# A change to a kernel

A Trainium2 kernel in Tile. Each change is traced through the code before it is run; then its result is given, and at the end why.

## The inputs

From the reference program:

~~~python
D_MODEL = 2048
BATCH = 1
SEQ = 512
DEPTH = 2
CHUNK = 64
N_META = 16
D_A = D_MODEL // 2
CONV_WIDTH = 31
H_B = 8
DH_B = D_MODEL // (2 * H_B)
D_C = D_MODEL // 8
H_IDX = 16
D_IDX = 64
TOPK_MAX = 256
Q_BLOCK = 128
N_BUCKETS = 32
MAX_DISTANCE = 128
D_MIX_EVEN = D_A + H_B * DH_B
EVEN_SPLITS = (D_A, D_A, D_A, H_B * DH_B, D_C, H_B * DH_B, H_IDX * D_IDX, D_IDX, H_IDX)
P_EVEN = sum(EVEN_SPLITS)
H_C = 16
DK_C = D_MODEL // H_C
DV_C = D_MODEL // H_C
D_REC = H_C * DK_C
N_EVEN = (DEPTH + 1) // 2
N_ODD = DEPTH // 2
RMS_EPS = 1e-6
LN_EPS = 1e-5
NEG_INF = -1e30
kernel_name = 'chunk_causal_hybrid_conv_dsa_hgrn2'
_drawn_inputs = setup_inputs
def setup_inputs(seed: int = 0) -> dict:
    key = jax.random.key(seed)
    ks = jax.random.split(key, 20)
    nrm = lambda k, shape, s: jax.random.normal(k, shape, jnp.float32) * s
    return {
        'x': nrm(ks[0], (BATCH, SEQ, D_MODEL), 1.0),
        'meta_tokens': nrm(ks[1], (N_META, D_MODEL), 1.0),
        'norm_gain': 1.0 + nrm(ks[2], (DEPTH, D_MODEL), 0.02),
        'final_norm_gain': 1.0 + nrm(ks[3], (D_MODEL,), 0.02),
        'rel_bias_table': nrm(ks[4], (N_BUCKETS, H_B), 0.5),
        'w_in_even': nrm(ks[5], (N_EVEN, D_MODEL, P_EVEN), D_MODEL ** -0.5),
        'conv_w': nrm(ks[6], (N_EVEN, CONV_WIDTH, D_A), CONV_WIDTH ** -0.5),
        'conv_b': nrm(ks[7], (N_EVEN, D_A), 0.01),
        'conv_ln_gain': 1.0 + nrm(ks[8], (N_EVEN, D_A), 0.02),
        'conv_ln_bias': nrm(ks[9], (N_EVEN, D_A), 0.01),
        'kv_norm_gain': 1.0 + nrm(ks[10], (N_EVEN, D_C), 0.02),
        'w_uk': nrm(ks[11], (N_EVEN, H_B, D_C, DH_B), D_C ** -0.5),
        'w_uv': nrm(ks[12], (N_EVEN, H_B, D_C, DH_B), D_C ** -0.5),
        'w_out_even': nrm(ks[13], (N_EVEN, D_MIX_EVEN, D_MODEL), D_MIX_EVEN ** -0.5),
        'w_in_odd': nrm(ks[14], (N_ODD, D_MODEL, 4 * D_REC), D_MODEL ** -0.5),
        'lb_logits': nrm(ks[15], (DEPTH, D_REC), 0.1),
        'rec_norm_gain': 1.0 + nrm(ks[16], (N_ODD, D_REC), 0.02),
        'w_out_odd': nrm(ks[17], (N_ODD, D_REC, D_MODEL), D_REC ** -0.5),
    }
def setup_inputs(seed=0):
    import zlib
    import numpy as np
    out = dict(_drawn_inputs(seed))
    spreads = {}
    factors = {'norm_gain': 2.893,
     'final_norm_gain': 8.64,
     'conv_b': 8.0,
     'conv_ln_gain': 31.73,
     'conv_ln_bias': 58.231,
     'kv_norm_gain': 8.0,
     'lb_logits': 8.0,
     'rec_norm_gain': 25.773}
    for name, (base, spread) in spreads.items():
        noise = np.random.default_rng([zlib.crc32(name.encode()), seed]).standard_normal(out[name].shape)
        drawn = base * np.exp(spread * noise) if base else spread * noise
        out[name] = __import__('jax').numpy.asarray(drawn.astype(out[name].dtype))
    for name, factor in factors.items():
        out[name] = (out[name] * factor).astype(out[name].dtype)
    return out
~~~

## The kernel

This version passes the check below. Parts that the changes do not touch are left out, as marked.

~~~python
import math
from contextlib import ExitStack
import numpy as np
import concourse.bass as bass
import concourse.bass_isa as bass_isa
import concourse.tile as tile
from concourse import mybir
from concourse._compat import with_exitstack
F32 = mybir.dt.float32
F32R = mybir.dt.float32r
F16 = mybir.dt.float16
U8 = mybir.dt.uint8
I32 = mybir.dt.int32
BF16 = mybir.dt.bfloat16
AF = mybir.ActivationFunctionType
OP = mybir.AluOpType
AX = mybir.AxisListType.X
SEQ = 512
NM = 16
T = SEQ + NM
HT = T // 2
D = 2048
KT = D // 128
HB = 8
NB = 4
# ... lines 26 to 48 left out
V_LB = V_LG + 8
V_KV = V_LB + 8
# ... lines 51 to 54 left out
S_KW, S_QI, S_C, S_GLU, S_GQ, S_GA = 0, 3, 1, 11, 27, 43
S_OE = 51
S_FQV = 67
S_G = S_FQV + 48
S_OO = S_G + 16
NS = S_OO + 16
@with_exitstack
def trunk_kernel(ctx: ExitStack, tc: tile.TileContext, x: bass.AP, w: bass.AP, wukv: bass.AP,
# ... lines 63 to 65 left out
    V, S, G, P, Q = nc.vector, nc.scalar, nc.gpsimd, nc.tensor, nc.sync
    def band(level):
        return tc.high_priority(level * 1000000)
    WGT, EVAC, SIDE, CONV = 5, 4, 3, 2
    consts = ctx.enter_context(tc.tile_pool(name="consts", bufs=1, side="left"))
    wpool = ctx.enter_context(tc.tile_pool(name="wpool", bufs=3, side="left"))
# ... lines 72 to 94 left out
    ones_c = ones_of(1.0 / 256, "ones_c")
    ones_a = ones_of(1.0 / 1024, "ones_a")
    ones_h = cst([128, 128], F32R, "ones_h")
    S.activation(ones_h, ones_c, AF.Copy, scale=2.0)
    eps_r = cst([128, 1], F32, "eps_r")
# ... lines 100 to 110 left out
    def col(c):
        return vec[:, c:c + 1]
    EXP = float(2 ** 23)
    queued = {}
    def all_sum(out, src, op=None):
        queued["G"] = G.partition_all_reduce(out, src, channels=128, reduce_op=op or bass_isa.ReduceOp.add)
    def half_exponent(u, total):
        V.tensor_scalar(u, total.bitcast(I32), 24, 23, op0=OP.logical_shift_right, op1=OP.logical_shift_left)
    def scale_from(total, name, pool=consts):
# ... lines 120 to 123 left out
        back = pool.tile([128, 1], F32, name=name + "b", bufs=1)
# ... lines 125 to 128 left out
    with band(WGT + 1):
        for i, (at, n) in enumerate(((V_G0, 16), (V_G1, 16), (V_LG, 8), (V_LB, 8), (V_KV, 2), (V_RG, 16))):
# ... lines 131 to 133 left out
        V.tensor_tensor(vmax, vmax, vmax, op=OP.mult)
# ... lines 135 to 138 left out
        for i, at in enumerate((V_G0, V_G1)):
            V.tensor_scalar(gains[:, i, :], vec[:, at:at + 16], xscale[i][0], None, op0=OP.mult)
    stat = cst([128, 3, 16], F32, "stat")
    with band(WGT + 1):
        V.memset(stat, 0.0)
    with band(CONV):
        V.tensor_scalar(vec[:, V_CW:V_CB], vec[:, V_CW:V_CB], 0.5, None, op0=OP.mult)
    def load_raw(s, pieces=1):
        w32 = wpool.tile([128, 2048], F32, name="w32", bufs=3)
        n = 2048 // pieces
        for i in range(pieces):
            queued["Q"] = Q.dma_start(w32[:, i * n:(i + 1) * n], w[s, :, i * n:(i + 1) * n])
        return w32
    def square_sum(src, ss):
        junk = wpool.tile([128, 2048], BF16, name="junk", bufs=1)
        S.activation(junk[:, :src.shape[-1]], src, AF.Square, accum_out=ss)
    def scales(total, back):
        u = wpool.tile([128, 1], I32, name="u", bufs=4)
        half_exponent(u, total)
        sc = wpool.tile([128, 1], I32, name="sc", bufs=4)
        V.tensor_scalar(sc, u, -1.0, 204 * EXP, op0=OP.mult, op1=OP.add)
        inv = wpool.tile([128, 1], I32, name="inv", bufs=4)
        V.tensor_scalar(inv, u, back, None, op0=OP.add)
        return sc.bitcast(F32), inv.bitcast(F32)
    def split_weights(src, sc):
        hi = wpool.tile([128, 1024], F16, name="wh", bufs=5)
        lo = wpool.tile([128, 1024], F16, name="wl", bufs=5)
        queued["S"] = S.activation(hi, src, AF.Identity, scale=sc)
        V.scalar_tensor_tensor(lo, src, sc, hi, op0=OP.mult, op1=OP.subtract)
# ... lines 168 to 178 stand in the diff
            known = scales(total, back)
        sc, inv = known
        halves = [split_weights(w32[:, 1024 * n:1024 * (n + 1)], sc) for n in range(2)]
        return [h[0] for h in halves], [h[1] for h in halves], inv
    flow, clock, tasks = [], [0.0], []
    def at(us, job):
        tasks.append((us, len(tasks), job))
    def catch_up(last=False):
        tasks.sort(key=lambda v: v[:2])
        while tasks and (last or tasks[0][0] < clock[0]):
            us, _, job = tasks.pop(0)
# ... lines 190 to 192 left out
            tasks.sort(key=lambda v: v[:2])
    def bank():
# ... lines 195 to 208 stand in the diff
                    kt = half * 8 + k
                    xh, xl = X[kt]
                    ws = slice(k * 128, k * 128 + 128)
                    if xh.shape[-1] == SEQ:
                        sl = slice(0, SEQ)
                    P.matmul(o, hi[half][:, ws], xh[:, sl], start=n == 0 and k == 0, stop=False)
                    P.matmul(o, hi[half][:, ws], xl[:, sl], start=False, stop=False)
                    mm = P.matmul(o, lo[half][:, ws], xh[:, sl], start=False, stop=n == 1 and k == 7)
                    clock[0] += 3 * o.shape[-1] / 2350
                    flow.append((clock[0], mm))
        return parts, inv
    def raw_stripes(X, gain, todo):
        jobs = []
        for w32, m, ring in todo:
            ring = [r or bank for r in ring]
            parts = [(r(), sl) for r, sl in zip(ring, columns(True))]
            jobs.append((w32, m, [(p[:, :sl.stop - sl.start], sl) for p, sl in parts]))
            with band(WGT):
# ... lines 227 to 230 left out
        for k in range(KT):
            for w32, m, parts in jobs:
                for o, sl in parts:
                    queued["P"] = P.matmul(o[:m], w32[:, k * 128:k * 128 + m], X[k][:, sl],
                                           start=k == 0, stop=k == KT - 1)
        return [parts for w32, m, parts in jobs]
    def put(dst, parts, inv):
        o = T - dst.shape[-1]
        for p, sl in parts:
            S.activation(dst[:, sl.start - o:sl.stop - o], p[:dst.shape[0]], AF.Identity, scale=inv)
    def evac(dst, parts, rstd):
        o = T - dst.shape[-1]
        for p, sl in parts:
            V.tensor_tensor(dst[:, sl.start - o:sl.stop - o], p[:dst.shape[0]], rstd[:dst.shape[0], sl],
                            op=OP.mult)
    def split_rounded(pool, src):
        xh = pool.tile([128, T], F32R, name="ch", bufs=2)
        xl = pool.tile([128, T], F32R, name="cl", bufs=2)
        S.activation(xh, src, AF.Identity)
        V.tensor_tensor(xl, src, xh.bitcast(F32), op=OP.subtract)
# ... lines 251 to 257 stand in the diff
        pieces = []
        step = HT if n == T else n
        for o in range(0, n, step):
            p = (ring[len(pieces)] or ps1)()
            for j, s in enumerate(src):
                P.matmul(p[:, :step], ones, s[:, o:o + step], start=j == 0, stop=j == len(src) - 1)
            pieces.append((p[:, :step], slice(o, o + step)))
        return pieces
    def rstd_from(pieces, dst, eps, tmp=None):
        for p, sl in pieces:
            S.activation(dst[:, sl], p, AF.Ln, bias=eps)
            done = S.activation(dst[:, sl], dst[:, sl], AF.Exp, scale=-0.5)
            if tmp is not None:
                t = tmp[:, sl]
                S.activation(t, dst[:, sl], AF.Square)
                V.scalar_tensor_tensor(t, p, eps, t, op0=OP.add, op1=OP.mult)
                S.activation(t, t, AF.Identity, scale=-0.5, bias=c15)
                V.tensor_tensor(dst[:, sl], dst[:, sl], t, op=OP.mult)
        return done
    bdram = dram.tile([HB, 16, BL], F32, name="bdram")
    mbd = dram.tile([HB, 128, T], F32, name="mbd")
    h1d = dram.tile([KT, 128, T], F32, name="h1d")
# ... lines 280 to 286 left out
    def waves(first, sums, at=0):
        steps = [sum_steps(first + 2 * p, first + 2 * p + 1, d, at) for p, d in enumerate(sums)]
        return [t for h in range(len(sums) + 5) for p in range(len(sums)) if 0 <= h - p < 6 for t in steps[p][h - p]]
    def send(todo, n, name="G"):
        with band(CONV), behind(name):
            for _ in range(min(n, len(todo))):
                dst, src, add = todo.pop(0)
                G.dma_start(dst, src, accum_op=OP.add if add else OP.bypass)
    xp = ctx.enter_context(tc.tile_pool(name="xp", bufs=KT, side="left"))
    r1 = tc.tile_pool(name="r1", bufs=2, side="left")
    E = r1.__enter__()
    ev = ExitStack()
    epools = {"es": E, "ek": E}
    def et(shape, dt, name, bufs):
        return epools[EROLE.get(name, "es")].tile(shape, dt, name=name, bufs=bufs)
    for role in ("ec", "ei", "em"):
        epools[role] = ev.enter_context(tc.tile_pool(name=role, bufs=2, side="right"))
    def wide(dt=F32):
        return E.tile([128, 2 * T], dt, name="pa", bufs=4)
    X0 = []
    xin = []
    wc = []
    with band(WGT + 1):
        for k in range(KT):
# ... lines 311 to 318 left out
            if k in (3, 10):
                wc.append(load_raw(S_C + k // 10))
            xin.append(hin)
    sums = []
    with band(EVAC):
        for k in range(KT):
            if k in {0:("acc",2),6:("acc",2),11:("L",5)}:
                acc0 = et([128, T], F32, *{0:("acc",2),6:("acc",2),11:("L",5)}[k])
                sums.append(acc0)
                S.activation(acc0, xin[k], AF.Square)
            else:
                sq = et([128, T], F32, "sq", 3)
                S.activation(sq, xin[k], AF.Square)
                V.tensor_tensor(acc0, acc0, sq, op=OP.add)
    rstd0 = et([128, T], F32, "rstd", 1)
    with band(EVAC):
        queued["S"] = rstd_from(mean_bcast(ones_d, sums, None, ring=(pso, ps1)), rstd0, eps_r)
    with band(WGT):
        for k in range(KT):
# ... lines 338 to 343 stand in the diff
                       ap=[[BL - 8, nq // 8], [-1, 8], [1, ns]])
    def wk(t):
        return NM + 128 * (t + 1)
    kw = et([128, T], F32, "qh", 2)
    ps, cps = raw_stripes(xin, V_G0, [(wkw, 80, (None, None)), (wc[0], 128, (ps1, ps1))])
    cps = [cps] + raw_stripes(xin, V_G0, [(wc[1], 128, (None, ps1))])
    with band(EVAC):
        evac(kw[:80], ps, rstd0)
    wiT = et([128, NB, NM], F32, "wiT", 1)
    with band(SIDE):
        p = ps1()
        with behind("P"):
# ... lines 356 to 360 left out
        G.dma_start(ki[:64], kw[:64])
        G.dma_start(ki[64:], kw[:64])
        kih = epools["ei"].tile([128, T], F32R, name="kih", bufs=1)
        kil = epools["ei"].tile([128, T], F32R, name="kil", bufs=1)
        S.activation(kih, ki, AF.Identity)
        V.tensor_tensor(kil[:64], ki[:64], kih[:64].bitcast(F32), op=OP.subtract)
        V.tensor_tensor(kil[64:], ki[64:], ki[64:], op=OP.subtract)
    back0 = xscale[0][1]
    half0 = cst([128, 1], F32, "half0")
    V.tensor_scalar(half0, back0, -EXP, None, op0=OP.add)
    cn = []
    csq = []
    for j in range(2):
        c = et([128, T], F32, "gb", 2)
        with band(EVAC):
            evac(c, cps[j], rstd0)
        with band(SIDE):
            sq = et([128, T], F32, "sq", 3)
            S.activation(sq, c, AF.Square)
        cn.append(c)
        csq.append(sq)
    with band(SIDE):
        mf = et([128, T], F32, "z", 8)
        G.dma_start(mf[:, :len(LEVELS) * 64], lmask)
# ... lines 385 to 388 left out
        G.dma_start(rt, relt)
        for o in range(0, BL, 352):
            oh = et([128, T], F32, "z", 8)
            G.dma_start(oh[:32, :352], onehot[:, o:o + 352])
            brow = et([128, T], F32, "z", 8)
            p = ps1()
            P.matmul(p[:HB, :352], rt, oh[:32, :352], start=True, stop=True)
# ... lines 396 to 407 stand in the diff
            w32 = wpool.tile([128, 2048], F32, name="w32", bufs=3)[:, :1024]
            Q.dma_start(w32, wukv[pr])
            hi = E.tile([128, 1024], F32R, name="uh", bufs=1)
            lo = E.tile([128, 1024], F32R, name="ul", bufs=1)
            S.activation(hi, w32, AF.Copy)
            V.tensor_tensor(lo, w32, hi.bitcast(F32), op=OP.subtract)
            ss = wpool.tile([128, 1], F32, name="ss", bufs=4)
            square_sum(w32[:, 512:], ss)
            all_sum(stat[:, 2, pr:pr + 1], ss)
        Ks = []
        for hh in range(2):
            Kh = et([128, T], F32, "Kh", 3)
            for half in range(2):
# ... lines 421 to 423 left out
                for k in range(2):
                    ws = slice((2 * hh + k) * 128, (2 * hh + k + 1) * 128)
                    for a, b in ((hi, 0), (hi, 1), (lo, 0)):
                        P.matmul(p[:, :HT], a[:, ws], CX[k][b][:, sl], start=n == 0, stop=n == 5)
                        n += 1
                S.activation(Kh[:, sl], p[:, :HT], AF.Copy, scale=128.0 ** -0.5)
            Ks.append(Kh)
        Vs = [et([128, 5, 128], F32, "Vt", 3) for _ in range(2)]
        for Vh in Vs:
            G.memset(Vh[:, 0, :], 0.0)
        for i, (s0, ns) in enumerate(blocks):
            p = ps1()
            n = 0
            for k in range(2):
                ws = slice(512 + k * 256, 512 + (k + 1) * 256)
                for a, b in ((hi, 0), (hi, 1), (lo, 0)):
                    P.matmul(p[:ns, :256], CX[k][b][:, s0:s0 + ns], a[:, ws], start=n == 0, stop=n == 5)
                    n += 1
            for hh in range(2):
                S.activation(Vs[hh][:ns, i, :], p[:ns, hh * 128:(hh + 1) * 128], AF.Copy)
        return Ks, Vs
    M = []
    for t in range(NB):
        m = et([128, wk(t)], F32, f"mask{t}", 1)
        with band(SIDE):
            G.memset(m, 0.0)
# ... lines 450 to 458 stand in the diff
        lo, up = slice(0, 64), slice(64, 128)
        with band(EVAC):
            for q, hi, lw, hf, other in ((qa, qa, ql, lo, up), (qb, ql, qb, up, lo)):
# ... lines 462 to 468 stand in the diff
            qs = slice(128 * t, 128 * (t + 1))
            with band(SIDE):
                for s0, s1 in (((0, W),) if W <= 512 else ((0, HT), (HT, W))):
                    p = ps1()
                    se = max(s1, s0 + 256)
                    P.matmul(p[:, :se - s0], q[:, qs], kih[:, s0:se], start=True, stop=False)
                    P.matmul(p[:, :se - s0], q[:, qs], kil[:, s0:se], start=False, stop=True)
                    r = et([128, T], F32, "sq", 3)
                    S.activation(r[:, :s1 - s0], p[:, :s1 - s0], AF.Relu)
                    V.scalar_tensor_tensor(M[t][:, s0:s1], r[:, :s1 - s0], wiT[:, t, h:h + 1],
# ... lines 479 to 485 stand in the diff
                m8 = et([128, 8], F32, "m8", 2)
                V.max(m8, M[t])
                V.match_replace(M[t], m8, M[t], TAKEN)
            V.tensor_scalar(M[t], M[t], -2e38, NEG, op0=OP.is_gt, op1=OP.mult)
            queued["K"] = V.memset(M[t][:64, wk(t) - 64:], NEG)
    def select_later(t):
        at(clock[0] + 9.0 + 2.4 * t, lambda: select(t))
    Z = []
    def glu(i):
        ps, inv = stripe(S_GLU + 2 * i, X0, half0)
        g = et([128, T], F32, "gt", 3)
# ... lines 497 to 505 stand in the diff
            put(v, ps, inv)
            V.memset(u[:, :CW - 1], 0.0)
# ... lines 508 to 510 left out
        with band(CONV), behind("K"):
            V.tensor_scalar(z, u[:, :T], col(V_CW + i * CW), col(V_CB + i), op0=OP.mult, op1=OP.add)
            for j in range(1, CW):
                V.scalar_tensor_tensor(z, u[:, j:j + T], col(V_CW + i * CW + j), z, op0=OP.mult, op1=OP.add)
        Z.append(z)
    def gate(s, name, keep=None, known=None):
        ps, inv = stripe(s, X0, back0, keep=keep, known=known)
        catch_up()
        dst = et([128, T], F32, name, 2)
        a = et([128, T], F32, "gt", 3)
        with band(EVAC):
            put(a, ps, inv)
            S.activation(dst, a, AF.Tanh, scale=0.5)
            V.scalar_tensor_tensor(dst, dst, 1.0, a, op0=OP.add, op1=OP.mult)
        return dst
    MB = []
    def attend(h, qh, gb, Kh, Vt):
        state = {}
        base = clock[0]
        def softmax(t, nq, q0, W):
            e = et([128, T], F32, "L", 5)
# ... lines 532 to 539 stand in the diff
            for i, (s0, s1) in enumerate(parts):
                p = ps1()
                P.matmul(p[:nq, :s1 - s0], qh[:, q0:q0 + nq], Kh[:, s0:s1], start=True, stop=True)
# ... lines 543 to 546 left out
            S.activation(L[:nq, :W], L[:nq, :W], AF.Exp, bias=st[:nq, i:i + 1], scale=-1.0,
                         accum_out=st[:nq, 2:3])
            V.reciprocal(st[:nq, 3:4], st[:nq, 2:3])
            S.activation(L[:nq, :W], L[:nq, :W], AF.Identity, scale=st[:nq, 3:4])
            return L
        def rows(t):
            with band(SIDE):
# ... lines 554 to 557 left out
        def turn(t):
            L = state[t]
            with band(SIDE):
# ... lines 561 to 565 left out
                else:
                    for j in range(t + 1):
                        P.transpose(p[:, j * 128:(j + 1) * 128], L[:, NM + 128 * j:NM + 128 * (j + 1)], ident)
                    S.activation(pt[:, 1:t + 2, :], p[:, :128 * (t + 1)], AF.Copy)
# ... lines 570 to 573 left out
        def values(t):
            pt = state[t]
            with band(SIDE):
# ... lines 577 to 592 left out
                else:
                    MB.append(mb)
        for t in range(NB + 1):
            start = base + ((3.0, 8.0, 13.0, 20.0, 22.0)[t] if h == 0 else 3.0 + 3.6 * t)
            at(start, lambda t=t: rows(t))
            at(start + 6.0, lambda t=t: turn(t))
            at(start + 8.5, lambda t=t: values(t))
    def head(h):
        def both():
            with band(SIDE):
                kv.append(keys_values(h // 2))
# ... lines 604 to 613 stand in the diff
        attend(h, qh, gb, kv[-1][0][h % 2], kv[-1][1][h % 2])
    kv = []
    gas = cst([128, 24], F32, "gas")
    gaq = cst([128, 4, 10], I32, "gaq")
# ... lines 618 to 620 left out
    def foreseen(sl, src):
        with band(EVAC):
            V.tensor_reduce(gasum[:, sl], src, axis=AX, op=OP.add)
            all_sum(gasum[:, sl], gasum[:, sl])
            half_exponent(gaq[:, 0, sl], gasum[:, sl])
            V.tensor_scalar(gaq[:, 1, sl], gaq[:, 0, sl], -1.0, 204 * EXP, op0=OP.mult, op1=OP.add)
    def foresee():
        with band(CONV), behind("S"):
            while seen:
                square_sum(*seen.pop(0))
            if left:
                s, n = left.pop(0)
                raw = wide()[:, :1024]
                S.dma_start(raw, w[s, :, 1024 * n:1024 * (n + 1)])
                seen.append((raw, gas[:, 23 - len(left):24 - len(left)]))
# ... lines 636 to 643 stand in the diff
    def layer_norm():
        def mean():
            with band(CONV):
                zs = et([128, T], F32, "acc", 2)
                V.tensor_tensor(zs, Z[0], Z[1], op=OP.add)
# ... lines 649 to 656 stand in the diff
                    if i == 0:
                        S.activation(vs_, Z[i], AF.Square)
                    else:
                        sq = et([128, T], F32, "sq", 3)
                        S.activation(sq, Z[i], AF.Square)
                        V.tensor_tensor(vs_, vs_, sq, op=OP.add)
# ... lines 663 to 669 stand in the diff
        at(clock[0] + 14.0, lambda: kept.append(mean()))
        at(clock[0] + 32.0, lambda: spread(kept[0]))
    def mix_scale():
        with band(SIDE):
# ... lines 674 to 677 left out
            sq = [vmax[:, i:i + 1] for i in range(6)]
            V.tensor_scalar(c[3], sq[2], 2048.0, None, op0=OP.mult)
            V.scalar_tensor_tensor(c[3], sq[3], 2.0, c[3], op0=OP.mult, op1=OP.add)
            V.tensor_tensor(c[3], c[3], c[0], op=OP.mult)
            V.scalar_tensor_tensor(c[4], c[2], 256.0, sq[4], op0=OP.mult, op1=OP.mult)
            V.tensor_tensor(c[4], c[4], c[1], op=OP.mult)
            V.tensor_tensor(c[3], c[3], c[4], op=OP.add)
            V.scalar_tensor_tensor(c[5], c[3], 16 * 2049.0, sq[0], op0=OP.mult, op1=OP.mult)
# ... lines 686 to 689 left out
    later = waves(S_OE, esum, 1024)
# ... lines 691 to 734 left out
    def mixed_forms(i):
        x, z = XA[i], MA[i]
        with band(SIDE):
# ... lines 738 to 742 left out
            if not parts:
                last = xp.tile([128, 2, T], F16, name="x", bufs=KT).rearrange("p a b -> p (a b)")
# ... lines 745 to 778 left out
    up = tc.tile_pool(name="up", bufs=2, side="right", reuse_waits="tile")
    U = up.__enter__()
# ... lines 781 to 784 left out
    oss = r2p.tile([128, 16, 2], F32, name="oss", bufs=1)
    raws = []
    def early_load(s):
        for o in (0, 1024):
            raw = ht([128, 1024], F32, "gw", 2)
            S.dma_start(raw, w[s, :, o:o + 1024])
            raws.append(raw)
    H1 = []
    HIN = []
    def residual0(name="h1", bufs=12):
        hin = U.tile([128, T], F32, name=name, bufs=bufs)
        G.dma_start(hin, x[len(HIN)])
        HIN.append(hin)
    with band(EVAC), behind("B7"):
# ... lines 799 to 806 left out
    def half_load(src):
# ... lines 808 to 810 left out
        t = spare.pop()
        Q.dma_start(t, src)
        return t
    def product(p, ws, xs, start=True, stop=True, resume=True):
        hi, lo = ws
        for k in range(8):
            sl = slice(k * 128, k * 128 + 128)
            xh, xl = xs[k]
            for i, (wt, xt) in enumerate(((hi, xh), (hi, xl), (lo, xh))):
                P.matmul(p, wt[:, sl], xt, start=start and k == i == 0, stop=stop and k == 7 and i == 2,
                         skip_group_check=stop and not start and resume)
# ... lines 822 to 828 stand in the diff
            done = S.activation(acc1, HIN[n], AF.Square)
        else:
            sq = U.tile([128, T], F32, name="sq1", bufs=2)
            done = S.activation(sq, HIN[n], AF.Square)
            V.tensor_tensor(acc1, acc1, sq, op=OP.add)
        S.dma_start(h1d[n], HIN[n])
    def fourth(src):
        t = U.tile([128, 1024], F32, name="w4", bufs=4)
        Q.dma_start(t, src)
        return t
    def pair_begin(p):
        w11, w12, w22 = w[S_OE + 2 * p, :, 1024:], w[S_OE + 2 * p, :, :1024], w[S_OE + 2 * p + 1, :, :1024]
        with band(WGT):
# ... lines 842 to 848 left out
            else:
                w12, w22 = fourth(w12), fourth(w22)
                ss = wpool.tile([128, 4], F32, name="ss4", bufs=2)
                with behind("S"):
                    for i, v in enumerate((w11, s1, w12, w22)):
                        square_sum(v, ss[:, i:i + 1])
# ... lines 855 to 860 left out
    def pair_corner(p, raw, scale, ring):
        sc, inv, ninv = scale
        with band(WGT):
            w11, s1 = split_weights(raw[0], sc), split_weights(raw[1], sc)
        with band(EVAC), behind("G"):
            while len(HIN) < min(KT, 2 * p + 4):
                residual0()
        ha, hb = HIN[2 * p], HIN[2 * p + 1]
        a, b, c = [ring()[:, :HT] for _ in range(3)]
        product(a, w11, x11)
        with band(EVAC):
            c1 = U.tile([128, T], F32, name="sq1", bufs=2)[:, :HT]
            S.activation(c1, a, AF.Identity, scale=inv)
# ... lines 874 to 877 left out
        with band(EVAC):
            add(hb[:, t2], c, ninv)
        return a, b, c
    def pair_rest(p, raw, scale, banks, following):
        sc, inv, ninv = scale
        a, b, c = banks
        d = esum[p]
        ha, hb = HIN[2 * p], HIN[2 * p + 1]
        with band(WGT):
            vs = [half_load(v) if p < 2 or i in (0, 2, 3) else v
                  for i, v in enumerate((d[1], raw[2], d[2], d[3], raw[3]))]
            s2, w12, s3 = [split_weights(v, sc) for v in vs[:3]]
        nxt = pair_begin(following) if following < 8 else None
        with band(WGT):
            s4, w22 = [split_weights(v, sc) for v in vs[3:]]
        for bank_, wt, xs, first, dst, scl in ((b, s2, u2, True, ha[:, t2], ninv), (a, w12, x21, False, ha[:, t1], inv),
                                               (b, s3, z3, False, hb[:, t2], inv), (c, s4, x22, False, ha[:, t2], inv),
# ... lines 895 to 902 stand in the diff
        return nxt
    mback = mxq[2]
# ... lines 905 to 910 left out
    begun = [pair_begin(0), pair_begin(1)]
    banks = [pair_corner(p, *begun[p], (bank, ps1)[p]) for p in range(2)]
# ... lines 913 to 919 stand in the diff
        wfz, wv = load_raw(S_FQV), load_raw(S_FQV + 2)
    ps0 = raw_stripes(H1, V_G1, [(wfz, 128, (None, None))])
    ps0 += raw_stripes(H1, V_G1, [(wv, 128, (ps1, ps1))])
    with band(EVAC):
        with tc.issue_after(done.ins):
            S.preload_act_table_set("natural_log_exp_and_others")
        rstd_from(mean_bcast(ones_d, [acc1], None), rstd1, eps_r)
    X1 = []
    with band(WGT):
        for n in range(KT):
            t = U.tile([128, 1024], F32, name="w4", bufs=4)[:, :T]
            V.tensor_tensor(t, H1[n], rstd1, op=OP.mult)
            X1.append(split(xp.tile([128, 2, T], F16, name="x", bufs=KT), t, gains[:, 1, n:n + 1]))
# ... lines 933 to 937 left out
    with band(SIDE):
        l0, l1 = vec[:, V_LL0:V_LL0 + 16], vec[:, V_LL1:V_LL1 + 16]
        lmx = ht([128, 16], F32, "lmx")
        V.tensor_tensor(lmx, l0, l1, op=OP.max)
        loglb = ht([128, 16], F32, "loglb")
        log1m = ht([128, 16], F32, "log1m")
        V.tensor_tensor(loglb, l1, lmx, op=OP.subtract)
        V.tensor_tensor(log1m, l0, lmx, op=OP.subtract)
# ... lines 946 to 949 left out
        V.tensor_tensor(le0, le0, le1, op=OP.add)
        S.activation(le0, le0, AF.Ln)
        V.tensor_tensor(loglb, loglb, le0, op=OP.subtract)
        V.tensor_tensor(log1m, log1m, le0, op=OP.subtract)
# ... lines 954 to 969 left out
        S.activation(hi, src, AF.Copy, scale=scale)
        V.scalar_tensor_tensor(lo, src, scale, hi, op0=OP.mult, op1=OP.subtract)
    def pairs(out, kh, kl, qh, ql):
        P.matmul(out, kh, qh, start=True, stop=False)
        P.matmul(out, kh, ql, start=False, stop=False)
        return P.matmul(out, kl, qh, start=False, stop=True)
    def rec_head(h, fz, q, v):
# ... lines 977 to 979 left out
        S.activation(a, a, AF.Exp, scale=-1.0)
        S.activation(a, a, AF.Ln, bias=1.0)
        b = ht([128, T], F32, "tb", 2)
        V.scalar_tensor_tensor(b, fz, 0.0, a, op0=OP.max, op1=OP.add)
        k = ht([128, T], F32, "k", 2)
        S.activation(k, b, AF.Exp, scale=-1.0, bias=log1m[:, hc])
        V.scalar_tensor_tensor(a, fz, 0.0, a, op0=OP.min, op1=OP.subtract)
# ... lines 987 to 991 left out
        S.activation(sg, sg, AF.Exp, scale=-1.0)
        S.activation(sg, sg, AF.Ln, bias=1.0)
        S.activation(sg, sg, AF.Exp, scale=-1.0)
        V.tensor_tensor(q, q, sg, op=OP.mult)
# ... lines 996 to 1004 left out
        A = ht([128, NB, 128], F32, "A", 2)
        kb, fb = k[:, NM:], f[:, NM:]
        def parts(slot, m, kall, q0):
            kh, kl, qh, ql = cur
# ... lines 1009 to 1011 left out
        def products():
            kh, kl, qh, ql = cur
            p = ps1()
            def slot(i):
                for j in range(NB):
                    ks, qs = slice(128 * j, 128 * (j + 1)), slice(64 * j, 64 * (j + 1))
                    last = pairs(p[:, 256 * i + 64 * j:256 * i + 64 * (j + 1)], kh[:, i, ks], kl[:, i, ks],
# ... lines 1019 to 1081 left out
        sq = ht([128, SEQ], F32, "sg", 2)
# ... lines 1083 to 1085 left out
        sl = ht([128, SEQ], F32R, "sl", 1)
        V.tensor_tensor(sl, sq, sh.bitcast(F32), op=OP.subtract)
# ... lines 1088 to 1090 left out
        P.matmul(p, ones_h, sl, start=False, stop=True)
        rstd_from([(p, slice(0, SEQ))], rs, eps_r)
        V.tensor_tensor(on, o, rs, op=OP.mult)
        ON.append(on)
    todo = waves(S_OO, osum)
    for h in range(16):
# ... lines 1097 to 1103 left out
        for dst, i in ((fz, 0), (q, 1), (v, 2)):
            if h or i == 1:
                ps, inv = stripe(S_FQV + 3 * h + i, X1, back1, wide=i != 1)
# ... lines 1107 to 1132 left out
    with band(SIDE):
        for c in range(2):
            square_sum(raws.pop(0), gss[:, 15, c:c + 1])
        gsum = ht([128, 16], F32, "gsum")
        V.tensor_reduce(gsum, gss, axis=AX, op=OP.add)
        all_sum(gstat, gsum)
        gu = ht([128, 16], I32, "gu")
        half_exponent(gu, gstat)
        gsc = ht([128, 16], I32, "gsc")
        V.tensor_scalar(gsc, gu, -1.0, 204 * EXP, op0=OP.mult, op1=OP.add)
        ginv = ht([128, 16], I32, "ginv")
        V.tensor_scalar(ginv, gu, back1, None, op0=OP.add)
# ... lines 1145 to 1149 left out
        oscale, oback = scale_from(gs[:, 0:1], "mo")
        V.tensor_scalar(gs[:, 1:2], oscale, 0.5, None, op0=OP.mult)
    def group(i):
        xa, xb = ON[i], ON[8 + i]
        t1, t2 = slice(0, HS), slice(HS, SEQ)
        with band(SIDE):
# ... lines 1156 to 1158 left out
            V.tensor_tensor(xa[:, t2], xa[:, t2], xb[:, t2], op=OP.subtract)
            V.tensor_tensor(xb[:, t2], xb[:, t2], xa[:, t1], op=OP.add)
            V.tensor_tensor(xb[:, t1], xb[:, t1], xb[:, t2], op=OP.subtract)
# ... lines 1162 to 1168 stand in the diff
            V.tensor_reduce(oq[:, 0, sl], oss[:, 8 * c:8 * c + 8, :].rearrange("p (a b) c -> p a (b c)", b=2),
                            axis=AX, op=OP.add)
# ... lines 1171 to 1180 stand in the diff
            hc = slice(h, h + 1)
            ps, inv = stripe(S_G + h, X1, back1, wide=False, known=(gsc[:, hc], ginv[:, hc]))
            g = ht([128, T], F32, "ta", 2)
            th = ht([128, T], F32, "tb", 2)
            with band(EVAC):
                put(g[:, :SEQ], ps, inv)
                S.activation(th[:, :SEQ], g[:, :SEQ], AF.Tanh, scale=0.5)
                V.scalar_tensor_tensor(g[:, :SEQ], th[:, :SEQ], 1.0, g[:, :SEQ], op0=OP.add, op1=OP.mult)
# ... lines 1189 to 1204 stand in the diff
        h2 = H2[n]
        if n == 0:
            S.activation(acc2[:, sl], h2[:, sl], AF.Square)
            sq = None
        else:
            sq = ht([128, SEQ], F32, "q", 2)
            last = S.activation(sq[:, sl], h2[:, sl], AF.Square)
            if n < KT - 1:
                V.tensor_tensor(acc2[:, sl], acc2[:, sl], sq[:, sl], op=OP.add)
        S.activation(h2[:, sl], h2[:, sl], AF.Identity, scale=col(V_GF + n))
        return (sq, last) if n == KT - 1 else None
    def residual(n):
        H2[n] = xp.tile([128, SEQ], F32, name="x", bufs=KT)
        G.dma_start(H2[n], h1d[n, :, NM:])
    def pair_weights(p):
        sa, sb, d = S_OO + 2 * p, S_OO + 2 * p + 1, osum[p]
        with band(WGT):
            return [split_weights(half_load(v), osc[:, p:p + 1])
# ... lines 1223 to 1226 left out
    def pair_stripes(n):
        p = n // 2
        w11, s1, s2, w12, s3, s4, w22 = pair_weights(p)
        inv, ninv = oinv[:, p:p + 1], oninv[:, p:p + 1]
        with band(EVAC):
# ... lines 1232 to 1236 left out
        with band(EVAC):
            c1 = ht([128, T], F32, "ta", 2)[:, :HS]
            S.activation(c1, a, AF.Identity, scale=inv)
# ... lines 1240 to 1243 left out
        with band(EVAC):
            add(hb[:, t2], c, ninv)
        product(b, s2, u2)
        with band(EVAC):
            add(ha[:, t2], b, ninv)
        product(a, w12, x21, start=False)
        with band(EVAC):
            add(ha[:, t1], a, inv)
        product(b, s3, z3, start=False)
        with band(EVAC):
            add(hb[:, t2], b, inv)
        product(c, s4, x22, start=False)
        with band(EVAC):
# ... lines 1257 to 1259 left out
        with band(EVAC):
            add(hb[:, t1], b, inv)
# ... lines 1262 to 1267 stand in the diff
        W = {n: load(S_OO + n, oback, known=(osc[:, 7:8], oinv[:, 7:8])) for n in (KT - 2, KT - 1)}
    for c in range(2):
        tk = slice(c * HS, (c + 1) * HS)
        for n in (KT - 2, KT - 1):
            p = bank()[:, :HS]
            hi, lo, inv = W[n]
            for half in range(2):
                product(p, (hi[half], lo[half]), cut(MO[8 * half:8 * half + 8], tk), half == 0, half == 1, False)
            with band(EVAC):
                V.scalar_tensor_tensor(H2[n][:, tk], p, inv, H2[n][:, tk], op0=OP.mult, op1=OP.add)
                got = add_square(n, tk)
        with band(EVAC):
            sq, last = got
            if c == 0:
                with tc.issue_after(last.ins):
# ... lines 1283 to 1285 left out
            P.matmul(p, ones_d, sq[:, tk], start=False, stop=True)
            rs = ht([128, SEQ], F32, "rs", 1)
            S.activation(rs[:, tk], p, AF.Ln, bias=eps_r)
            rsp = ps1()[:, :HS]
            S.activation(rsp, rs[:, tk], AF.Exp, scale=-0.5)
        with band(EVAC if c else SIDE):
            at = 0
# ... lines 1293 to 1311 left out
def _layout(inputs):
# ... lines 1313 to 1318 left out
    at = 0
# ... lines 1320 to 1326 left out
    order = [("kw", 0)] + [("c", j) for j in range(2)] + [("qi", j) for j in range(8)]
# ... lines 1328 to 1364 left out
def kernel(**inputs):
# ... lines 1366 to 1371 left out
    for name in _ORDER:
        arrays[f"in_{name}_dram"] = lay[name]
        args.append(nc.dram_tensor(f"in_{name}_dram", lay[name].shape,
                                   mybir.dt.from_np(lay[name].dtype), kind="ExternalInput").ap())
    args.append(nc.dram_tensor("out_0_dram", (KT, 128, SEQ), F32, kind="ExternalOutput").ap())
# ... lines 1377 to 1381 left out
~~~

## The check

Each version is built for the chip and then run in the instruction-level simulator with its race detector on. The run must end, and the outputs must be finite and agree with the reference within bounds. A version can fail by a data race, a semaphore race, a deadlock, NaN or inf, wrong values, a read of memory that it has not written, or a refusal by the build. The simulator fills memory that was never written with NaN and refuses most reads of bytes that still belong to an earlier tile. Tile gives a tile its slot at its first write; tiles of one tag take their slots in the order in which the code first writes them, while other ready work may be reordered; a deadlock over slots is found when the kernel is built.

## Change 1, to the kernel above

~~~diff
--- before.py
+++ after.py
@@ -168,11 +168,11 @@
         return hi, lo
     def behind(name):
         return tc.issue_after(queued[name].ins) if name in queued else ExitStack()
-    def load(s, back, keep=None, known=None):
+    def load(s, back, keep=None, known=None, early="S"):
         w32 = load_raw(s)
         if known is None:
             ss = wpool.tile([128, 1], F32, name="ss", bufs=4)
-            with behind("S"):
+            with behind("S"), behind(early):
                 square_sum(w32, ss)
             total = wpool.tile([128, 1], F32, name="tot", bufs=4) if keep is None else keep
             all_sum(total, ss)
@@ -195,14 +195,15 @@
         return main_ps.tile([128, 512], F32, name="mps", bufs=3)
     def columns(wide):
         return (slice(0, HT), slice(HT, T)) if wide else (slice(NM, T),)
-    def stripe(s, X, back, wide=True, order=(0, 1), ring=None, keep=None, known=None):
+    def stripe(s, X, back, wide=True, order=(0, 1), ring=None, keep=None, known=None, early="S"):
         catch_up()
         cols = columns(wide)
         ring = [r or bank for r in ring or (None, None)]
         parts = [(r(), sl) for r, sl in zip(ring, cols)]
         parts = [(p[:, :sl.stop - sl.start], sl) for p, sl in parts]
-        with band(WGT):
-            hi, lo, inv = load(s, back, keep, known)
+        with band(WGT), behind("V"):
+            hi, lo, inv = load(s, back, keep, known, early)
+        queued.pop("V", None)
         for n, half in enumerate(order):
             for o, sl in parts:
                 for k in range(8):
@@ -251,7 +252,7 @@
         return xh, xl
     def split(pair, src, scale):
         xh, xl = pair[:, 0, :], pair[:, 1, :]
-        S.activation(xh, src, AF.Identity, scale=scale)
+        queued["A"] = S.activation(xh, src, AF.Identity, scale=scale)
         V.scalar_tensor_tensor(xl, src, scale, xh, op0=OP.mult, op1=OP.subtract)
         return xh, xl
     def mean_bcast(ones, src, tmp, n=T, ring=(None, None)):
@@ -338,6 +339,7 @@
             t = et([128, T], F32, "sq", 3)
             V.tensor_tensor(t, xin[k], rstd0, op=OP.mult)
             X0.append(split(xp.tile([128, 2, T], F16, name="x", bufs=KT), t, gains[:, 0, k:k + 1]))
+        queued["X0"] = queued["A"]
     def bias_rows(h, q0, nq, s0, ns):
         return bass.AP(tensor=bdram.tensor,
                        offset=bdram.offset + h * 16 * BL + s0 - q0 + BOFF,
@@ -396,12 +398,15 @@
             S.activation(brow[:HB, :352], p[:HB, :352], AF.Copy)
             G.dma_start(bdram[:, :, o:o + 352], brow[:HB, None, :352].to_broadcast([HB, 16, 352]))
     CX = []
-    with band(SIDE):
-        rc = et([128, T], F32, "acc", 2)
-        rstd_from(mean_bcast(ones_c, csq, None), rc, eps_r, et([128, T], F32, "sq", 3))
-        for j in range(2):
-            V.scalar_tensor_tensor(cn[j], cn[j], col(V_KV + j), rc, op0=OP.mult, op1=OP.mult)
-            CX.append(split_rounded(E, cn[j]))
+    def latent():
+        with band(EVAC):
+            rc = et([128, T], F32, "acc", 2)
+            rstd_from(mean_bcast(ones_c, csq, None), rc, eps_r, et([128, T], F32, "sq", 3))
+        with band(SIDE):
+            for j in range(2):
+                V.scalar_tensor_tensor(cn[j], cn[j], col(V_KV + j), rc, op0=OP.mult, op1=OP.mult)
+                CX.append(split_rounded(E, cn[j]))
+    at(6.0, latent)
     blocks = [(0, NM)] + [(NM + 128 * b, 128) for b in range(NB)]
     def keys_values(pr):
         with band(WGT):
@@ -450,9 +455,8 @@
             G.memset(m[:64, wk(t) - 64:], NEG)
         M.append(m)
     def scores(j):
-        ps, inv = stripe(S_QI + j, X0, back0, wide=False)
+        ps, inv = stripe(S_QI + j, X0, back0, wide=False, early="X0" if j == 0 else "S")
         catch_up()
-        send(later, 2)
         qab = E.tile([128, 2 * SEQ], F32R, name=("uh", "ul")[j % 2], bufs=1)
         qa, qb = qab[:, :SEQ], qab[:, SEQ:]
         ql = wide(F32R)[:, :SEQ]
@@ -462,7 +466,9 @@
                 S.activation(hi[hf], ps[0][0][hf], AF.Identity, scale=inv[hf])
                 V.scalar_tensor_tensor(lw[hf], ps[0][0][hf], inv[hf], hi[hf].bitcast(F32),
                                        op0=OP.mult, op1=OP.subtract)
-                G.dma_start(q[other], ql[hf])
+                queued["X"] = G.dma_start(q[other], ql[hf])
+        if j:
+            send(later, 2, "X")
         def dots(t, hh):
             h, W = 2 * j + hh, wk(t)
             q = (qa, qb)[hh]
@@ -479,7 +485,7 @@
                                            M[t][:, s0:s1], op0=OP.mult, op1=OP.add)
         for t in range(NB):
             for hh in range(2):
-                at(clock[0] + 7.0 + 1.2 * (2 * t + hh), lambda t=t, hh=hh: dots(t, hh))
+                at(clock[0] + (7.0 if j else 14.0) + 1.2 * (2 * t + hh), lambda t=t, hh=hh: dots(t, hh))
     def select(t):
         with band(SIDE):
             for _ in range(TOPK // 8):
@@ -497,9 +503,9 @@
         with band(EVAC):
             for p, sl in ps:
                 S.activation(g[:, sl], p, AF.Tanh, scale=inv)
-        aside(i > 2)
+        aside(2 if i else 0, i > 2)
         ps, inv = stripe(S_GLU + 2 * i + 1, X0, back0)
-        aside(i > 2)
+        aside(2 if i else 0, i > 2)
         v = et([128, T], F32, "gt", 3)
         u = et([128, CW - 1 + T], F32, "u", 2)
         with band(EVAC):
@@ -532,8 +538,6 @@
             queued[f"B{h}"] = G.dma_start(e[:nq, :W], bias_rows(h, q0, nq, 0, W))
             if t < NB:
                 queued["B"] = G.dma_start(e[:, :W], M[t], accum_op=OP.add)
-                if h >= 6:
-                    send(later, 1, "B")
             L = e
             st = et([128, 4], F32, "st", 3)
             parts = ((0, W),) if W <= 512 else ((0, HT), (HT, W))
@@ -604,10 +608,10 @@
         if h % 2 == 0:
             at(clock[0] + 10.0, both)
         gb = gate(S_GQ + 2 * h, "gb", stat[:, 1, h:h + 1])
-        aside(True)
+        aside(1, True)
         ps, inv = stripe(S_GQ + 2 * h + 1, X0, back0)
         catch_up()
-        aside(True)
+        aside(1, True)
         qh = et([128, T], F32, "qh", 2)
         with band(EVAC):
             put(qh, ps, inv)
@@ -636,8 +640,8 @@
         if len(left) == 7:
             foreseen(slice(0, 8), gas[:, :16].rearrange("p (a b) -> p a b", b=2))
             V.tensor_scalar(gaq[:, 2, :8], gaq[:, 0, :8], back0, None, op0=OP.add)
-    def aside(late):
-        send(later, 1 if late else 2)
+    def aside(n, late):
+        send(later, n)
         if late:
             foresee()
     rz = None
@@ -649,8 +653,9 @@
                 for i in range(2, 8):
                     V.tensor_tensor(zs, zs, Z[i], op=OP.add)
                 mu = et([128, T], F32, "acc", 2)
-                for p, sl in mean_bcast(ones_a, [zs], None):
-                    S.activation(mu[:, sl], p, AF.Copy)
+                with band(EVAC):
+                    for p, sl in mean_bcast(ones_a, [zs], None):
+                        S.activation(mu[:, sl], p, AF.Copy)
                 vs_ = et([128, T], F32, "acc", 2)
                 for i in range(8):
                     V.tensor_tensor(Z[i], Z[i], mu, op=OP.subtract)
@@ -663,7 +668,7 @@
             return vs_
         def spread(vs_):
             nonlocal rz
-            with band(CONV):
+            with band(EVAC):
                 rz = et([128, T], F32, "acc", 2)
                 rstd_from(mean_bcast(ones_a, [vs_], None), rz, eps_l)
         kept = []
@@ -822,7 +827,7 @@
     def cut(X, sl):
         return [(xh[:, sl], xl[:, sl]) for xh, xl in X]
     def add(dst, p, scale):
-        V.scalar_tensor_tensor(dst, p, scale, dst, op0=OP.mult, op1=OP.add)
+        return V.scalar_tensor_tensor(dst, p, scale, dst, op0=OP.mult, op1=OP.add)
     def first_square(n):
         nonlocal done
         if n == 0:
@@ -895,8 +900,9 @@
                                                (b, w22, z4, False, hb[:, t1], inv)):
             product(bank_, wt, xs, start=first)
             with band(EVAC):
-                add(dst, bank_, scl)
+                last = add(dst, bank_, scl)
                 if wt is s4:
+                    queued["V"] = last
                     first_square(2 * p)
                 elif wt is w22:
                     first_square(2 * p + 1)
@@ -913,7 +919,7 @@
     for p in range(8):
         if p > 1:
             banks.append(pair_corner(p, *begun[p], bank))
-        nxt = pair_rest(p, *begun[p], banks[p], p + 2 if p == 0 else p + 1 if p > 1 else 8)
+        nxt = pair_rest(p, *begun[p], banks[p], p + 1 if p else 8)
         if nxt:
             begun.append(nxt)
     with band(WGT):
@@ -1162,7 +1168,8 @@
             FA[i] = split(form_slot(SLOTS[2 * i]), xa, gs[:, 1:2])
             FB[i] = split(form_slot(SLOTS[2 * i + 1]), xb, gs[:, 1:2])
     oq = ht([128, 5, 8], F32, "oq")
-    osc, oinv, oninv = oq[:, 2, :].bitcast(I32), oq[:, 3, :].bitcast(I32), oq[:, 4, :]
+    osci, oinvi, oninv = oq[:, 2, :].bitcast(I32), oq[:, 3, :].bitcast(I32), oq[:, 4, :]
+    osc, oinv = oq[:, 2, :], oq[:, 3, :]
     def pair_scales(c):
         sl = slice(4 * c, 4 * c + 4)
         with band(EVAC):
@@ -1171,10 +1178,19 @@
             all_sum(oq[:, 1, sl], oq[:, 0, sl])
             u = ht([128, 4], I32, "ou", 2)
             half_exponent(u, oq[:, 1, sl])
-            V.tensor_scalar(osc[:, sl], u, -1.0, 204 * EXP, op0=OP.mult, op1=OP.add)
-            V.tensor_scalar(oinv[:, sl], u, oback, None, op0=OP.add)
-            V.tensor_scalar(oninv[:, sl], oinv[:, sl].bitcast(F32), -1.0, None, op0=OP.mult)
-    ahead = 1
+            V.tensor_scalar(osci[:, sl], u, -1.0, 204 * EXP, op0=OP.mult, op1=OP.add)
+            V.tensor_scalar(oinvi[:, sl], u, oback, None, op0=OP.add)
+            V.tensor_scalar(oninv[:, sl], oinv[:, sl], -1.0, None, op0=OP.mult)
+    ahead = 0
+    def early_square():
+        nonlocal ahead
+        for c in range(2):
+            square_sum(raws.pop(0), oss[:, ahead, c:c + 1])
+        ahead += 1
+        if ahead < KT:
+            early_load(S_OO + ahead)
+        if ahead % 8 == 0:
+            pair_scales(ahead // 16)
     early_load(S_OO)
     for i in range(8):
         for h in (i, 8 + i):
@@ -1189,16 +1205,9 @@
             with band(SIDE):
                 V.scalar_tensor_tensor(ON[h], ON[h], col(V_RG + h), g[:, :SEQ], op0=OP.mult, op1=OP.mult)
             with band(CONV), behind("S"):
-                if raws:
-                    for c in range(2):
-                        square_sum(raws.pop(0), oss[:, ahead - 1, c:c + 1])
-                if ahead < KT:
-                    early_load(S_OO + ahead)
-                ahead += 1
-            if ahead in (9, 17):
-                pair_scales(ahead // 16)
+                if h not in (0, 8) or i:
+                    early_square()
         group(i)
-    osc, oinv = osc.bitcast(F32), oinv.bitcast(F32)
     acc2 = ht([128, SEQ], F32, "sg", 2)
     H2 = [None] * KT
     def add_square(n, sl, gain=True):
@@ -1262,6 +1271,9 @@
             add_square(n + 1, slice(0, SEQ))
     for n in range(0, KT - 2, 2):
         pair_stripes(n)
+        if ahead < KT:
+            with band(CONV), behind("S"):
+                early_square()
     with band(WGT):
         for n in (KT - 2, KT - 1):
             residual(n)
~~~

### Trace

1. Hunks in order.
- `load` and `stripe` gain `early`. The square is put behind two instructions, the weight load behind `queued["V"]`, and that entry is then popped.
- `split` records `queued["A"]`, and the X0 loop copies it to `queued["X0"]`.
- The rc/CX block becomes `latent`, queued by `at(6.0, latent)`. Tags: "acc", "sq", "ch", "cl", plus PSUM from `ps1`.
- `scores`: the send moves after the X DMAs and is skipped at j=0. The j=0 dots start at +14.
- `aside(n, late)` takes new counts, and the send in `softmax` is gone.
- `layer_norm`: band changes only.
- `add` returns its instruction, and `queued["V"]` is set at s4.
- The order of `pair_begin` changes (`p + 1 if p else 8`).
- `osc`/`oinv` become float views beside the integer `osci`/`oinvi`. `early_square` replaces the inline squares and also runs after `pair_stripes`.

2. Do the new edges have sources? `queued["A"]` is set by each `split`. The X0 loop calls it for 16 k before the copy, so `queued["X0"]` is the activation of k=15. `stripe(... early="X0" if j == 0 ...)` comes later in the code. `behind` returns an empty `ExitStack` for an absent name, so "V" is harmless before the pairs. The edges run from earlier to later instructions on one engine. The square for S_QI reads only its w32 and writes junk and ss, and X0's activations need none of these. No cycle.

3. `queued["V"]`: `last = add(dst, bank_, scl)` is now a real instruction, since `add` returns. The final value is pair 7's s4 add. The first `stripe` in `rec_head`'s loop places its vector splits behind it. That add needs banks and weights traced earlier, none from the new stripe. The wh/wl tiles (bufs=5) keep code order. Closed.

4. Is CX filled before `keys_values`? The clock starts at 0, and `raw_stripes` does not advance it. A narrow stripe adds 16 × 3·512/2350 = 10.46 us, a wide one 32 × 3·264/2350 = 10.8. The catch_up at clock 0 finds 6.0 < 0 false. The next one, after either kind of stripe, finds it true and runs `latent`. `both` is queued at `clock[0] + 10.0`, which is at least 10, so it sorts after 6.0. CX is appended first, cn and csq having been written before.

5. Slots held by the delay. csq holds two of the three "sq" slots, and latent's temporary takes the third. Do dots of j=0 ask for "sq" before latent is traced? They are queued no earlier than 10.46+14, so latent precedes them. "gb" (bufs=2) holds both cn until `split_rounded`. Its next user is `gate`, whose tile is allocated after its stripe and catch_up, later than latent. rc in "acc" follows the two sums tiles, which `rstd0` has consumed, and layer_norm's tiles come later. The same tag order is kept.

6. Dots of j=0 read `qab` named "uh" with bufs=1, and j=2 takes that slot again. They run at 24.5 to 32.9 if scores is the first stripe. Can scores(2) write before the last of them is traced? With three scores back to back, scores(2) ends at 31.4, leaving n=6 (31.66) and n=7 (32.86) untraced. The driver loop is in left-out lines, so this order is not known. Suppose it holds: those dots need the old q, kih, kil, an "sq" slot and M[3], none written by j=2 before them. If catch_up ties them to a later stripe's matmul, that stripe needs a main bank: "mps" has three, scores(2) occupies one, and even a wide stripe takes two. The wait resolves, as other ready work may be reordered. With glu between scores the clock is beyond 60 before scores(2). No cycle in the printed lines.

7. Are all weight sums still sent? Old sends: scores 16, glu 3·4+5·2 = 22, heads 16, softmax 2·4 = 8, total 62. New: scores 7·2 = 14, glu 7·4 = 28, heads 16, total 58. `later` is built by `waves(S_OE, esum, 1024)` over `steps` of the same `sum_steps` for each sum. `pair_rest` reads `esum[p]` for p 0..7, so there are eight equal lists, if `sum_steps` treats the pairs alike (its body is left out). The length is then a multiple of 8. Counts of 56 or less finish under both, while 64 or more were unfinished in the old code too, and would need a drain in left-out lines. No multiple of 8 lies in 59..62. The drop of four therefore loses no entry that used to be sent, if a drain in left-out lines takes what remains.

8. `send(later, 2, "X")`: X is the last `G.dma_start(q[other], ql[hf])`, on the same queue and earlier. The Trainium skill ("DMA: Bandwidth & Descriptors") says one queue gives no completion order between DMAs. The sends touch DRAM sums rather than q, so nothing rests on that order; Tile's dependencies carry the rest. `foresee` runs as often as before: 5·2 in glu and 16 in heads.

9. Pair order. `begun` starts with 0 and 1. p=0: following 8, none. p=1: following 2, appended as begun[2]. p=2: 3, and so on to p=6: 7; p=7: 8, none. `pair_corner(2, *begun[2])` finds its entry. Raw tiles of pair 2 are now held across less work than before (formerly across rest 1). "w4" bufs 4 takes two tiles per pair from 2 on; at p≥2 the pair's own two and the next two make four, as before. `half_load`'s spare lines are left out, but the number of halves before rest 2 is unchanged.

10. `early_square`, by hand. `early_load(S_OO)` loads stripe 0. i=0: h=0 and h=8 skip, since `h not in (0, 8) or i` is false. i=1, h=1: pops two raws, writes oss[:,0,0:2], ahead=1, loads stripe 1. i=1..7 gives 14 calls, ahead=14, stripe 14 loaded. At ahead=8, `pair_scales(0)` reads oss 0..7, all written. After pair_stripes(0): oss[14], ahead=15, load 15. After pair_stripes(2): oss[15], ahead=16, no load, `pair_scales(16 // 16 = 1)` reads oss 8..15. Further calls are guarded by `ahead < KT`. raws never runs empty, because `early_load(S_OO)` puts in two and each `early_square` that pops two loads two more while `ahead < KT`.

11. Are scales read before they are written? pair_stripes(0), (2), (4), (6) use p=0..3, from `pair_scales(0)`. n=8 uses p=4, traced after pair_scales(1) at n=2. The final `load` uses osc[:, 7:8], also written. `osci` and `osc` are views of the same oq row, so the dependency is on one tile. The type is I32 on write and F32 on read, as the old rebinding gave. `oninv` reads `oinv` as float, formerly by bitcast. `nonlocal ahead` has its binding `ahead = 0` before the def.

12. Does the late square block a slot? "gw" has two buffers: the two squares free them before the next two DMAs. junk is single and serial on ScalarE. `behind("S")` points to an earlier split activation. pair_stripes(8)'s splits wait for pair_scales(1), which waits only for squares behind pair 1's splits. No loop.

13. Bands in mean, spread and latent alter priority only. "acc" order zs, mu, vs_, rz is the same, each freed by earlier readers.

14. Weighing: the riskiest new access is the p=4..7 column of osc, now written after the head loop. It is closed by `pair_scales(ahead // 16)` at ahead=16, traced at n=2 before n=8. What remains is slot behaviour around the delayed dots and the unprinted driver. The forecast is a pass.

Verdict before the run: it passes the check (chance of passing: 84 in 100).

### Result

The version passed the check.

## Why change 1 passed

A near version produced NaN or inf:

~~~text
NonfiniteError: wh_22202 has 130812 nonfinite elements, 99.8016357421875%
~~~

From that version to this one:

~~~diff
--- before.py
+++ after.py
@@ -1169,5 +1169,6 @@
             FB[i] = split(form_slot(SLOTS[2 * i + 1]), xb, gs[:, 1:2])
     oq = ht([128, 5, 8], F32, "oq")
-    osc, oinv, oninv = oq[:, 2, :].bitcast(I32), oq[:, 3, :].bitcast(I32), oq[:, 4, :]
+    osci, oinvi, oninv = oq[:, 2, :].bitcast(I32), oq[:, 3, :].bitcast(I32), oq[:, 4, :]
+    osc, oinv = oq[:, 2, :], oq[:, 3, :]
     def pair_scales(c):
         sl = slice(4 * c, 4 * c + 4)
@@ -1178,7 +1179,7 @@
             u = ht([128, 4], I32, "ou", 2)
             half_exponent(u, oq[:, 1, sl])
-            V.tensor_scalar(osc[:, sl], u, -1.0, 204 * EXP, op0=OP.mult, op1=OP.add)
-            V.tensor_scalar(oinv[:, sl], u, oback, None, op0=OP.add)
-            V.tensor_scalar(oninv[:, sl], oinv[:, sl].bitcast(F32), -1.0, None, op0=OP.mult)
+            V.tensor_scalar(osci[:, sl], u, -1.0, 204 * EXP, op0=OP.mult, op1=OP.add)
+            V.tensor_scalar(oinvi[:, sl], u, oback, None, op0=OP.add)
+            V.tensor_scalar(oninv[:, sl], oinv[:, sl], -1.0, None, op0=OP.mult)
     ahead = 0
     def early_square():
@@ -1208,5 +1209,4 @@
                     early_square()
         group(i)
-    osc, oinv = osc.bitcast(F32), oinv.bitcast(F32)
     acc2 = ht([128, SEQ], F32, "sg", 2)
     H2 = [None] * KT
~~~

The easiest place to break is the second `pair_scales` call. Over the head loop `ahead` reaches only 14. `pair_scales(0)` runs at 8, but `pair_scales(1)` runs at 16, from the `early_square()` after `pair_stripes(2)`, where the loop is already past the old line `osc, oinv = osc.bitcast(F32), oinv.bitcast(F32)`.

A nested function looks its outer name up when it is called. In the near version the late call therefore finds `osc` and `oinv` as F32 views. `V.tensor_scalar(osc[:, sl], u, -1.0, 204 * EXP, ...)` then stores the number 204·2^23 − u as a float, where an I32 output stores it as the bit pattern of a power of two. For moderate exponents that number is about 10^9. It scales weights into an F16 `wh` tile and overflows. The message fits: 130812 is 99.80% of the 128 × 1024 = 131072 elements of one `wh` tile. That the tile belongs to pair 4 or later is likely, since the message names no pair.

In the passing version writes go through `osci` and `oinvi`, always I32. Reads go through `osc` and `oinv`, always F32, and nothing is rebound, so the call's time no longer matters. The old kernel kept both calls before the rebinding. The deciding rule, late name lookup with the output type setting the conversion, comes from the code and Python; the message supports it.

On a chip. No chip run of this version is shown, and a pass in the simulator leaves that open.

The trace in hindsight. The forecast was right. Steps 10 and 11 decided it: the recount of `ahead` (14 after the loop, 16 after `pair_stripes(2)`) holds, and the column for p=4 is written before n=8. Step 11 noted "I32 on write and F32 on read, as the old rebinding gave" but did not see that the old rebinding would have spoiled the late write, so the real risk was closed only in passing.

Step 12 is false in "waits only for squares behind pair 1's splits": `pair_scales(1)` reads oss 8..15. Entries 8..13 come from the head loop, 14 follows `pair_stripes(0)`, and only 15 follows `pair_stripes(2)`.

Steps 6, 7 and 9 rested partly on left-out lines; the result settles their doubts about deadlock and lost sends for this build.

To carry over. When a call to a nested function moves past a line that rebinds a name it uses, check which dtype view that name holds at each call, above all where integer arithmetic builds float bit patterns.
